# A change to a kernel

A Trainium2 kernel in raw Bass. Each change is traced through the code before it is run; then its result is given, and at the end why.

## The inputs

From the reference program:

~~~python
D_MODEL = 1024
BATCH = 1
SEQ = 256
DEPTH = 1
CHUNK = 64
Q_BLOCK = 128
EPS = 1e-6
FOX_HEADS = 4
FOX_DIM = 128
GDN_HEADS = 4
GDN_DK = 128
GDN_DV = 128
GDN_CONV = 4
SB_HEADS = 4
SB_DIM = 128
MEM_TOKENS = 256
MEM_HEADS = 4
MEM_DIM = 128
D_FF = 2816
FFN_CONV = 3
N_BRANCH = 3
FOX_W = FOX_HEADS * FOX_DIM
GDN_KW = GDN_HEADS * GDN_DK
GDN_VW = GDN_HEADS * GDN_DV
SB_W = SB_HEADS * SB_DIM
MEM_W = MEM_HEADS * MEM_DIM
IN_SPLITS = (
    FOX_W, FOX_W, FOX_W, FOX_HEADS,
    GDN_KW, GDN_KW, GDN_VW, GDN_HEADS, GDN_HEADS, GDN_VW,
    SB_W, SB_W, SB_W,
    N_BRANCH * D_MODEL,
)
N_IN = sum(IN_SPLITS)
RET_WIDTH = D_MODEL // 2
RET_HEADS = 4
RET_HEAD_DIM = RET_WIDTH // RET_HEADS
CONV_WIDTH = D_MODEL - RET_WIDTH
CONV_GROUPS = 8
CONV_K = 3
MIX_WIDTH = RET_WIDTH + CONV_WIDTH
IN_COLS = 4 * RET_WIDTH + 3 * CONV_WIDTH
CHUNK_2 = 128
ROPE_BASE = 10000.0
N_GROUPS = 8
EXPERTS_PER_GROUP = 8
N_EXPERTS = N_GROUPS * EXPERTS_PER_GROUP
TOP_K = 2
MOE_BLOCK = 128
def setup_inputs(seed=0):
    out = dict(first_inputs(seed))
    for name, value in second_inputs(seed + 1).items():
        if name != "x":
            out[name + "_2"] = value
    return out
def setup_inputs(seed=0):
    import zlib
    import numpy as np
    out = dict(_drawn_inputs(seed))
    spreads = {}
    factors = {'fox_qnorm': 5.192,
     'fox_knorm': 7.632,
     'gdn_onorm': 3.56,
     'gate_bias': 8.0,
     'norm_xq': 8.0,
     'norm_mem': 8.0,
     'mq_norm': 8.0,
     'mk_norm': 8.0,
     'ffn_conv_b': 4.565,
     'ret_gn_w_2': 5.577,
     'norm2_w_2': 3.207,
     'router_g_b_2': 8.0,
     'router_e_b_2': 8.0,
     'final_norm_w_2': 2.845}
    for name, (base, spread) in spreads.items():
        noise = np.random.default_rng([zlib.crc32(name.encode()), seed]).standard_normal(out[name].shape)
        drawn = base * np.exp(spread * noise) if base else spread * noise
        out[name] = __import__('jax').numpy.asarray(drawn.astype(out[name].dtype))
    for name, factor in factors.items():
        out[name] = (out[name] * factor).astype(out[name].dtype)
    return out
~~~

## The kernel

This version passes the check below. Parts that the changes do not touch are left out, as marked.

~~~python
from contextlib import ExitStack
import numpy as np
import concourse.bass as bass
from concourse import mybir
ALU = mybir.AluOpType
ACT = mybir.ActivationFunctionType
F32 = mybir.dt.float32
I32 = mybir.dt.int32
BF16 = mybir.dt.bfloat16
F32R = mybir.dt.float32r
AX = mybir.AxisListType.X
P = 128
T = 256
TT = T // P
D = 1024
DC = D // P
H = 4
CHUNK = 64
# ... lines 19 to 26 left out
SCALE = P ** -0.5
# ... lines 28 to 30 left out
UNIT = 2048
RAW = 5
HIGH = 3
def columns(*parts):
    at, n = {}, 0
    for name, width in parts:
        at[name] = slice(n, n + width)
        n += width
    return at, n
C1, NC1 = columns(("ident", P), ("ones", 256), ("inv1024", P), ("eps", 1), ("before", P), ("slots", CAP),
                  ("outranks", E), ("steps", MAXPASS - 1),
# ... lines 42 to 48 stand in the diff
                  ("conv2", 12), ("rows", 3))
# ... lines 50 to 55 stand in the diff
    UNITS += [f"U{_c}" for _c in (2 * _j + 2, 2 * _j + 3) if _c < FC] + [f"D{_j}"]
_d = UNITS.index("D0")
UNITS[_d:_d + 2] = ["U4", "D0"]
UNITS += [f"{_w}{_u}" for _w in ("q2", "k2", "v2", "gc2", "u2", "gb2", "g2", "o20", "o21") for _u in range(2)]
ORDER = {name: n for n, name in enumerate(UNITS)}
def program(nc, c1_in, c2_in, sm_in, rb_in, x_in, mem_in, dense_in, rows_w_in, router_w_in, final_w_in, experts_in, out):
    with ExitStack() as ctx:
        sems = {}
        def sem(name):
            if name not in sems:
                sems[name] = ctx.enter_context(nc.semaphore(name))
            return sems[name]
# ... lines 68 to 70 left out
        psum = ctx.enter_context(nc.psum_tensor("psum", [P, 8, 512], F32))
        warm_out = ctx.enter_context(nc.sbuf_tensor("warm_out", [P, 16], F32))
        last_pass_i = ctx.enter_context(nc.sbuf_tensor("last_pass_i", [P, 1], I32))
        def half(v, w=T):
            return v.rearrange("p (a b) -> p a b", b=w)
# ... lines 76 to 87 left out
        A, FREE = carve("a", 0, ("gdn_qk", H, 2, T), ("gdn_v", H, T), ("kd", 2 * H, 2, P), ("k_in", 2 * H, P),
                        ("k_tail", 2 * H, P), ("eg", H, T))
        RING = FREE
        raw = carve("w", RING, ("raw", RAW, UNIT))[0]["raw"]
# ... lines 92 to 95 left out
        B, LATE = carve("all", RINGS_END, ("c1", C1_EARLY), ("sm", NSM), ("rb", 72), ("c1_late", NC1 - C1_EARLY),
# ... lines 97 to 99 left out
        H_AT = LATE - 3 * DC * T
        h_high, h_low = rounded("h_high", H_AT, DC, T), rounded("h_low", H_AT + DC * T, DC, T)
        AB, _ = carve("a", LATE, ("t", 2 * H, P), ("u", 2 * H, P), ("fox_q", H, T), ("fox_k", H, T), ("fox_v", TT, 512),
# ... lines 103 to 125 left out
        M, _ = carve("m", LATE, ("mem", DC, T), ("hm_hi", DC, T), ("hm_lo", DC, T), ("q", H, T), ("k", H, T), ("v", TT, 512),
# ... lines 127 to 131 left out
        F, _ = carve("f", LATE + DC * T, ("y", 3, 2, T), ("sa", 3, T), ("act", 2, T), ("act_hi", 4, T), ("act_lo", 4, T),
# ... lines 133 to 136 left out
        R, _ = carve("r", LATE, ("cat", DC, T), ("q", H, T), ("k", H, T), ("kraw", H, T), ("v", TT, 512), ("qraw", H, T),
# ... lines 138 to 142 left out
        R_G = LATE + DC * T + 6 * W4
        R_END = -(-_ // 8) * 8
        r_gained = rounded("r_gained_high", R_G, DC, T), rounded("r_gained_low", R_END, DC, T)
# ... lines 146 to 153 left out
        tok_w = carve("y", 0, ("w", D))[0]["w"]
        tok_sq = carve("y", H_AT + 2 * DC * T, ("sq", TT, 4, T))[0]["sq"]
        tok_out = carve("y", H_AT, ("out", TT, D))[0]["out"]
        tok_st = X["r"].rearrange("p a b -> p (a b)")
# ... lines 158 to 166 left out
        class Banks:
            def __init__(self, name, banks):
                self.banks, self.name, self.units = banks, name, {}
            def fill(self, pe, unit):
                n = len(self.units)
                self.units[unit] = n
                b, use = n % len(self.banks), n // len(self.banks)
                if use:
                    pe.wait_ge(sem(f"{self.name}_empty{b}"), use)
                return psum[:, self.banks[b], :]
            def filled(self, ins, unit):
                ins.then_inc(sem(f"{self.name}_full{self.units[unit] % len(self.banks)}"), 1)
# ... lines 179 to 189 left out
            def wait(self, eng, unit):
                n = self.units[unit]
                eng.wait_ge(*self.full(unit))
                return psum[:, self.banks[n % len(self.banks)], :]
            def release(self, eng, unit):
                eng.sem_inc(sem(f"{self.name}_empty{self.units[unit] % len(self.banks)}"), 1)
# ... lines 196 to 198 left out
        aux = Banks("aux", (4, 5, 6, 7))
# ... lines 200 to 223 left out
        def loaded(name):
            n = place(name)
            return sem(f"unit_loaded{n}"), 16 * (1 + len([u for u in UNITS[:ORDER[name]] if place(u) == n]))
# ... lines 227 to 250 left out
        def _(pe):
# ... lines 252 to 261 left out
            HI = (h_high, h_low)
# ... lines 263 to 270 left out
            def unit(name, src=HI, ready=None, order=range(DC), by_chunk=False, between=None):
                w, seen = parts(name, DC), [0]
                ps = half(proj.fill(pe, name))
                for k, i in [(k, i) for k in order for i in range(2)] if by_chunk else [(k, i) for i in range(2) for k in order]:
                    if between and (k, i) == (order[0], 1):
                        between()
                    chunk_ready(ready, k, seen)
                    last = product(ps[:, i, :], chunk_of(w, k, slice(i * P, (i + 1) * P)), chunk_of(src, k, slice(None)),
                                   k == order[0] and not (by_chunk and i), k == order[-1], skip_group_check=by_chunk)
                proj.filled(last, name)
                done[name] = proj.full(name)
            def unit_tok(name, src=HI, between=None):
                w = parts(name, DC)
                ps = half(proj.fill(pe, name))
                for t in range(TT):
                    for k in range(DC):
                        last = product(ps[:, t, :], chunk_of(src, k, slice(t * P, (t + 1) * P)), chunk_of(w, k, slice(None)),
                                       k == 0, k == DC - 1)
                    if t == 0 and between:
                        between()
                proj.filled(last, name)
                done[name] = proj.full(name)
# ... lines 293 to 312 left out
            def total(name):
                pe.wait_ge(sem("group_sums_kept"), NORMS.index(name) + 1)
# ... lines 315 to 322 left out
            def spread(name, roots, width):
                pe.wait_ge(sem("inverted"), HEAD_NORMS.index(name) + 1)
# ... lines 325 to 331 left out
            def unit_in_pieces(name, steps):
# ... lines 333 to 335 left out
                for k in range(DC):
# ... lines 337 to 340 left out
                    pe.wait_ge(sem("gained_low"), gained("mix", k))
# ... lines 342 to 379 left out
            def decay(q):
# ... lines 381 to 492 left out
            def state_o(n):
                t, po = n // 2, CHUNK * (n % 2)
                ps = aux.fill(pe, f"o{n}")
                pe.wait_ge(sem("gdn_vnew"), n + 1)
# ... lines 497 to 500 left out
                for hd in range(H):
                    un = t * H + hd
                    vn = A["vnew"][po:po + CHUNK, hd * P:(hd + 1) * P]
                    last = mm(ps[:, hd * CHUNK:(hd + 1) * CHUNK], vn,
                              A["kd"][po:po + CHUNK, un, 0, po:po + CHUNK], start=(n == 0 and hd == 0),
                              stop=(hd == H - 1), skip_group_check=True)
                aux.filled(last, f"o{n}")
            def state_d(n):
                t, po = n // 2, CHUNK * (n % 2)
                ps = aux.fill(pe, f"dS{n}")
                pe.wait_ge(sem("gdn_vnew"), n + 1)
                for hd in range(H):
                    un = t * H + hd
                    last = mm(ps[:, hd * P:(hd + 1) * P], A["k_tail"][po:po + CHUNK, un, :],
                              A["vnew"][po:po + CHUNK, hd * P:(hd + 1) * P], start=True, stop=True)
                aux.filled(last, f"dS{n}")
# ... lines 517 to 523 stand in the diff
                def middle():
                    for hd in (2 * (lv // 3), 2 * (lv // 3) + 1):
# ... lines 526 to 530 left out
            def gate(b, hf, p):
                unit(f"g{b}{hf}{p}")
            def o_unit(b, hf, p, src, ready):
                unit_o(f"o{b}", 2 * hf + p, src, ready)
            def branch(b, src, ready, steps):
                steps = iter(steps)
                def step():
                    f = next(steps, None)
                    if f:
# ... lines 540 to 547 stand in the diff
                        step()
            branch("a", ya, "ya", [
# ... lines 550 to 634 left out
            def down(j):
# ... lines 636 to 638 left out
                for c, n in sorted(steps, key=lambda step: step[1] // 2) if ends else steps:
                    if n == 0:
                        pe.wait_ge(sem("ffn_act"), 2 * j + c + 1)
                    last = product(down_ps[n // 2][:, n % 2, :], chunk_of(w, c, slice(n * P, (n + 1) * P)),
                                   chunk_of((act_high, act_low), (2 * j + c) % 4, slice(None)),
                                   j == 0 and c == 0 and n % 2 == 0, ends and c == 1, skip_group_check=True)
                    if ends and c == 1 and n % 2:
                        aux.filled(last, f"down{n // 2}")
                    elif not ends and n == DC - 1:
# ... lines 648 to 652 left out
            for c in range(4, FC, 2):
                if c + 2 < FC:
                    up(c + 2)
# ... lines 656 to 675 stand in the diff
                q, k = R["q"][:, hd, :], R["k"][:, hd, :]
                mm(ps[:, 0:T], k[:, 0:P], q, start=True, stop=True)
                aux.filled(mm(ps[:, T:384], k[:, P:T], q[:, P:T], start=True, stop=True), f"rs{hd}")
# ... lines 679 to 681 left out
            pv("ro", 0, "ret_p", R["pt"], R["v"]); pv("ro", 1, "ret_p", R["pt"], R["v"])
            ret_scores(2); ret_scores(3)
            unit("gc21")
            pv("ro", 2, "ret_p", R["pt"], R["v"]); pv("ro", 3, "ret_p", R["pt"], R["v"])
# ... lines 686 to 766 left out
            def add_zeros(n):
                for z in range(n):
                    mm(psum[:, z % 4, 0:P], X["zero"][:, 0:P], X["zero"][:, 0:P], start=False, stop=False,
                       skip_group_check=True)
# ... lines 771 to 779 left out
            def gather(c, bank, i):
                for t in range(TT):
                    last = mm(psum[:, bank, i * P:(i + 1) * P], X["htok"][:, t, c * P:(c + 1) * P],
# ... lines 783 to 787 left out
            def gate_up(i, j, first=False):
                pe.wait_ge(sem(f"gu_loaded{j}"), 16 * GU_PIECES[j] if first else (i + LOADED_BY[j]) * 16)
                for k in range(DC):
                    if first and j == 0 and k % 2 == 0:
                        if k:
                            gather_pair(k // 2 + 1) if k < DC - 2 else None
                        pe.wait_ge(sem("xt_lo_kept" if k < DC // 2 else "xt_hi_kept"), k // 2 % 2 + 1)
# ... lines 795 to 801 stand in the diff
                                  X["xt"][:, k, CAP * j:CAP * (j + 1)],
                                  expert_gu(j, k)[:, :, s * P:(s + 1) * P], start=(k == 0), stop=(k == DC - 1))
                    if first and j == 0 and k in (1, 3, 5):
                        last.then_inc(sem("gate_up"), 1)
                last.then_inc(sem("gate_up"), 1)
            def group_pass(i, first=False):
                pe.wait_ge(sem("placed"), i + 1)
                if first:
# ... lines 810 to 819 left out
                gate_up(i, 0, first)
                gate_up(i, 1, first)
                for j in range(GROUP):
                    q = i * GROUP + (j + 1)
                    if j >= 2:
                        gate_up(i, j, first)
                    if j == 0:
                        pe.wait_ge(sem("places"), i + 1)
                    for t in range(TT):
                        last = nc.tensor.transpose(psum[:, 7, 256 + t * P:256 + (t + 1) * P],
                                                   X["sg"][:, t, j * P:(j + 1) * P], ident)
# ... lines 831 to 837 stand in the diff
                    if first or j >= 2:
                        pe.wait_ge(sem(f"dn_loaded{j}"), (i + DN_PIECES[j]) * 16)
                    for c in range(4):
                        if j == 3 and c == 2:
                            pe.wait_ge(sem("dn_loaded3_hi"), (i + 1) * 16)
                        for s in range(4):
                            last = mm(psum[32 * s:32 * s + 32, 7, 0:256], X["actT"][:, CAP * c:CAP * (c + 1)],
                                      expert_dn[j][:, c, s * T:(s + 1) * T], start=(c == 0), stop=(c == 3))
                        if first and j == 0 and c < 3:
# ... lines 847 to 863 left out
        def _(act):
            chain = [0]
            ac = nc.scalar.activation
            def link(ins):
                chain[0] += 1
                ins.then_inc(sem("act_chain"), 1)
                act.wait_ge(sem("act_chain"), chain[0])
# ... lines 871 to 881 left out
            def keep_sums(name):
                act.wait_ge(sem("group_sums"), NORMS.index(name) + 1)
                ps = psum[:, aux.banks[aux.units[f"ms_{name}"] % len(aux.banks)], :]
                ac(sq[:, 1, :], ps[:, 0:T], ACT.Copy).then_inc(sem("group_sums_kept"), 1)
# ... lines 886 to 895 left out
            def high_parts(name, src, dst):
                for q in range(DC // 2):
                    act.wait_ge(sem("normed"), chunks(name, 2 * q + 1))
                    ac(dst[:, 2 * q:2 * q + 2, :], src[:, 2 * q:2 * q + 2, :], ACT.Copy).then_inc(sem("input_high"), 1)
            def gained_high(name, src, ready, gain, dst, meanwhile=None):
                for k in range(DC):
# ... lines 902 to 905 left out
                    ac(dst[:, k, :], src[:, k, :], ACT.Copy, scale=S_(gain, k)).then_inc(sem("gained_high"), 1)
            w_next = [0]
            def ahead(name, n=HIGH):
                while w_next[0] <= min(ORDER[name] + n, LAST):
                    w = UNITS[w_next[0]]
                    act.wait_ge(*loaded(w))
                    if w_next[0] >= HIGH:
                        act.wait_ge(*done[UNITS[w_next[0] - HIGH]])
                    ac(high(w), raw[:, place(w), :], ACT.Copy).then_inc(sem("w_high"), 1)
                    w_next[0] += 1
# ... lines 916 to 920 left out
            def first_high(name, q):
                n = UNIT // WEIGHT_PIECES[name]
                ac(high(name)[:, q * n:(q + 1) * n], raw[:, place(name), q * n:(q + 1) * n], ACT.Copy).then_inc(sem("w_high"), 1)
            for q in range(4):
                if q % 2 == 0:
                    act.wait_ge(sem(f"x_loaded{q // 2}"), 16)
                for k in range(2 * q, 2 * q + 2):
                    ac(m_gained[0][:, k, :], x[:, k, :], ACT.Copy, scale=S_("norm_mix", k)).then_inc(sem("gained_high"), 1)
                if q % 2 == 0:
                    act.wait_ge(sem("first_half_loaded") if q == 0 else loaded(UNITS[0])[0], 16)
                first_high(UNITS[0], q)
            act.wait_ge(*loaded(UNITS[1]))
            first_high(UNITS[1], 0)
            squares("mix", x, lambda q: (sem(f"x_loaded{q // 2}"), 16))
# ... lines 935 to 945 left out
            for nm, first in (("gq", 0), ("gk", H), ("gv", 2 * H)):
                for u in range(2):
                    if nm == "gv":
                        ps = half(proj.wait(act, f"{nm}{u}"))
                    else:
                        ahead({"gq": "gv1", "gk": f"gz{u}"}[nm], 0)
                        act.wait_ge(sem("up_scaled"), first // 2 + u + 1)
# ... lines 953 to 975 left out
            for hd in range(H):
                act.wait_ge(sem("gdn_silu"), H + hd + 1)
                if hd == 0:
                    act.wait_ge(sem("normed"), chunks("mix"))
# ... lines 980 to 996 left out
            for q in range(2):
                ps = aux.wait(act, f"decay{q}")
# ... lines 999 to 1033 left out
            for t in range(TT):
                ps = aux.wait(act, f"turn_k{t}")
                for hd in range(H):
                    un = t * H + hd
                    ac(A["k_in"][:, un, :], ps[:, hd * P:(hd + 1) * P], ACT.Copy, scale=A["tok"][:, t, 12 + hd:13 + hd])
                    last = ac(A["k_tail"][:, un, :], ps[:, hd * P:(hd + 1) * P], ACT.Copy,
                              scale=A["tok"][:, t, 4 + hd:5 + hd])
# ... lines 1041 to 1057 left out
            def turned(name, hd, buf, n, done):
                ps = aux.wait(act, f"{name}{hd}")
                link(ac(buf[:, hd % 2, 0:n], ps[:, 0:n], ACT.Copy))
                aux.release(act, f"{name}{hd}")
# ... lines 1062 to 1068 stand in the diff
                if n >= 2:
                    act.wait_ge(sem("gate_used"), n - 1)
                for i in range(2):
                    br = "abc".index(b)
                    last = ac(A["gsb"][:, n % 2, i * T:(i + 1) * T], ps[:, i, :], ACT.Sigmoid,
                              bias=S_("gate_b", br * DC + hf * 4 + 2 * p + i))
                link(last)
                proj.release(act, f"g{b}{hf}{p}")
                act.sem_inc(sem("gate"), 1)
                ng[0] += 1
                ahead(f"g{b}{hf}{p}")
# ... lines 1080 to 1097 left out
            def sb_log(hd):
                ps = aux.wait(act, f"sz{hd}")
                if hd >= 2:
                    act.wait_ge(sem("yc"), hd - 1)
                w = A["pt"][:, hd % 2, :]
                if hd == 0:
                    act.wait_ge(sem("ya"), H)
                link(ac(w, ps[:, 0:384], ACT.Abs))
                link(ac(w, w, ACT.Exp, scale=-1.0))
                ac(w, w, ACT.Ln, bias=1.0).then_inc(sem("sb_ln"), 1)
            def sb_exp(hd):
                act.wait_ge(sem("sb_s"), hd + 1)
                ac(A["pt"][:, hd % 2, :], A["s"][:, hd % 2, :], ACT.Exp).then_inc(sem("sb_a"), 1)
            def o_evac(n):
# ... lines 1112 to 1119 stand in the diff
            for hd in range(H):
                ac(sq[:, hd, :], A["gdn_v"][:, hd, :], ACT.Square).then_inc(sem("head_squares"), 1)
            ahead("oc_0")
            root("oss_sum", sq[:, 0, :])
            gates("c", 1, 0); gates("c", 1, 1)
            ahead("oc_1")
            gates("b", 0, 0); gates("b", 0, 1)
            act.wait_ge(*done["oc_1"])
            squares("mem", mem_raw, lambda q: (sem("mem_loaded"), 16), mem_sq)
            gates("b", 1, 0)
            keep_sums("mem")
            gates("b", 1, 1)
# ... lines 1132 to 1166 left out
            def mem_exp(hd):
# ... lines 1168 to 1170 left out
                for t in range(TT):
                    n = TT * hd + t
                    last = ac(M["s"][:, hd % 2, t * T:(t + 1) * T], ps[:, t, :], ACT.Exp, bias=st[:, 2 + t:3 + t],
                              scale=rq[:, n:n + 1], accum_out=st[:, 4 + t:5 + t])
# ... lines 1175 to 1200 left out
            def tap(c):
# ... lines 1202 to 1210 left out
                for g in range(2):
                    ch = g * FC + c
                    last = ac(F["y"][:, c % 3, g, :], ps[:, g, :], ACT.Identity, bias=S_("ffn_b", ch),
                              scale=S_("ffn_conv", 3 * ch + 2))
# ... lines 1215 to 1226 left out
            gained_high("n1", x, added(2), "norm1", r_gained[0])
            squares("n1", x, added(2))
# ... lines 1229 to 1237 stand in the diff
            mean_root("n1")
            ahead("q20")
            turn_raw("q", 1)
            high_parts("n1", R["cat"], h_high)
# ... lines 1242 to 1275 left out
            for hd in range(H):
                ac(sq[:, hd, :], R["qraw"][:, hd, :], ACT.Square).then_inc(sem("head_squares"), 1)
# ... lines 1278 to 1310 left out
            def keep_htok(hf):
                for t in range(TT):
                    ps = proj.wait(act, f"htok{t}{hf}")
                    ac(X["htok"][:, t, hf * 512:(hf + 1) * 512], ps, ACT.Copy,
                       scale=X["count"][:, 22 + t:23 + t]).then_inc(sem("htok"), 1)
# ... lines 1316 to 1319 left out
            for t in range(TT):
                last = ac(X["r"][:, t, 8:16], X["lg"][:, t, 0:8], ACT.Exp, bias=X["r"][:, t, 1:2],
                          scale=X["count"][:, 22 + t:23 + t], accum_out=X["r"][:, t, 2:3])
            last.then_inc(sem("router_exp"), 1)
            act.wait_ge(sem("expert_max"), 1)
            for t in range(TT):
                last = ac(X["r"][:, t, 40:48], X["r"][:, t, 32:40], ACT.Exp, bias=X["r"][:, t, 4:5],
                          scale=X["count"][:, 22 + t:23 + t])
            last.then_inc(sem("router_exp"), 1)
            def keep_xt(q):
                nm = "xt_lo" if q < 2 else "xt_hi"
                act.wait_ge(sem(nm), q % 2 + 1)
                ac(X["xt"][:, 2 * q:2 * q + 2, :], half(psum[:, 4 + q % 2, 0:T], P),
                   ACT.Copy).then_inc(sem(f"{nm}_kept"), 1)
# ... lines 1334 to 1338 left out
            def group_pass(i, first=False):
                if not first:
                    act.wait_ge(sem("xt_lo"), i + 2)
                    ac(X["xt"][:, 0:4, :], half(psum[:, 4, :], P), ACT.Copy).then_inc(sem("xt_lo_kept"), 1)
                for j in range(GROUP):
                    q = i * GROUP + (j + 1)
                    act.wait_ge(sem("gate_up"), q + 3)
                    ac(X["sil"], psum[:, GU_BANK[j % 2], 0:P], ACT.Silu).then_inc(sem("e_silu"), 1)
                    act.wait_ge(sem("scatter"), q)
                    ac(X["scat"], psum[:, 7, 256:512], ACT.Copy).then_inc(sem("scatter_kept"), 1)
                    act.wait_ge(sem("e_turned"), q)
                    ac(X["actT"], psum[:, GU_BANK[j % 2], 256:384], ACT.Copy).then_inc(sem("e_actT"), 1)
# ... lines 1351 to 1357 left out
            for t in range(TT):
# ... lines 1359 to 1364 stand in the diff
            chain = [0]
            def link(ins):
                chain[0] += 1
                ins.then_inc(sem("dve_chain"), 1)
                dve.wait_ge(sem("dve_chain"), chain[0])
            roots = [0]
            def inverse_root(rs):
                roots[0] += 1
                dve.wait_ge(sem("root_ready"), roots[0])
                link(V.reciprocal(rs, rs))
            def inverse_heads(rs):
                inverse_root(rs)
# ... lines 1377 to 1411 left out
            def lows(name, n=0):
                while w_next[0] <= min(ORDER[name] + n, LAST):
                    w = UNITS[w_next[0]]
                    dve.wait_ge(sem("w_high"), pieces(w_next[0]))
                    V.tensor_tensor(low(w), raw[:, place(w), :], high(w).bitcast(F32),
                                    ALU.subtract).then_inc(sem("w_low"), 1)
                    w_next[0] += 1
# ... lines 1419 to 1446 left out
            def conv(nm, u):
# ... lines 1448 to 1450 left out
                for s in (1, 2, 3):
                    for i in range(2):
                        ch = 2 * n + i
                        o = conv_dst(ch)[:, s:T]
                        ins = V.scalar_tensor_tensor(o, ps[:, i, 0:T - s], S_("gdn_conv", 4 * ch + 3 - s), o,
# ... lines 1456 to 1511 left out
            for q in range(2):
                ps = half(aux.wait(dve, f"decay{q}"))
# ... lines 1514 to 1606 left out
            for lv in range(len(LEVELS)):
                pair = (2 * (lv // 3), 2 * (lv // 3) + 1)
# ... lines 1609 to 1621 stand in the diff
                if lv == 1:
                    link(V.memset(A["full_u"], 0.0))
                for hd in pair:
                    if lv % 3 == 0:
                        fnorm(hd)
            for t in range(TT):
# ... lines 1628 to 1635 stand in the diff
                for hd in range(H):
                    o, d = A["state"][:, hd, :], ps[:, hd * P:(hd + 1) * P]
                    if n == 0:
                        last = V.tensor_copy(o, d)
                    else:
                        last = V.scalar_tensor_tensor(o, o, A["eg"][:, hd, (n + 1) * CHUNK - 1:(n + 1) * CHUNK], d,
                                                      ALU.mult, ALU.add)
                link(last)
                aux.release(dve, f"dS{n}")
                dve.sem_inc(sem("gdn_state"), 1)
            def vnew(n):
                t, po = n // 2, CHUNK * (n % 2)
                ps = aux.wait(dve, f"wS{n}")
                link(V.tensor_tensor(half(A["vnew"][po:po + CHUNK, :], P), A["v_in"][po:po + CHUNK, t * H:(t + 1) * H, :],
                                     half(ps[po:po + CHUNK, :], P), ALU.add))
                aux.release(dve, f"wS{n}")
                dve.sem_inc(sem("gdn_vnew"), 1)
            def sb_keep(hd):
                ps = psum[:, 4 + aux.units[f"sz{hd}"] % 4, 0:384]
                s = A["s"][:, hd % 2, :]
                dve.wait_ge(sem("sb_ln"), hd + 1)
                link(V.scalar_tensor_tensor(s, ps, 0.0, A["pt"][:, hd % 2, :], ALU.max, ALU.add))
                V.tensor_tensor(s, s, C("sb_neg"), ALU.mult).then_inc(sem("sb_lk"), 1)
            def sb_masked(hd):
                dve.wait_ge(sem("sb_sum"), hd + 1)
                ps = psum[:, 4 + aux.units[f"sz{hd}"] % 4, 0:384]
                link(V.tensor_tensor(A["s"][:, hd % 2, :], ps, C("sb_mask"), ALU.add))
                aux.release(dve, f"sz{hd}")
                dve.sem_inc(sem("sb_s"), 1)
            ng = [0]
            def mix(b, hf, p):
                n = ng[0]
                u = 2 * hf + p
                ps = proj.wait(dve, f"o{b}{u}")
                dve.wait_ge(sem("gate"), n + 1)
                g = A["gsb"][:, n % 2, :]
                o = A["mixed"][:, 2 * u:2 * u + 2, :].rearrange("p a b -> p (a b)")
                if b == "a":
                    link(V.tensor_tensor(A["tmp2"][:, u, :], ps, g, ALU.mult))
                elif b == "c":
                    link(V.tensor_tensor(A["tmp"], ps, g, ALU.mult))
                    link(V.tensor_tensor(A["tmp2"][:, u, :], A["tmp2"][:, u, :], A["tmp"], ALU.add))
                else:
                    link(V.tensor_tensor(A["tmp"], ps, g, ALU.mult))
                    link(V.tensor_tensor(o, A["tmp2"][:, u, :], A["tmp"], ALU.add))
                    c = slice(2 * u, 2 * u + 2)
                    split(mixed[0][:, c, :], mixed[1][:, c, :], A["mixed"][:, c, :]).then_inc(sem("mixed"), 1)
                proj.release(dve, f"o{b}{u}")
# ... lines 1684 to 1691 stand in the diff
            mix("c", 0, 0); lows("gc11"); mix("c", 0, 1)
            inverse_heads(sq[:, 0, :])
# ... lines 1694 to 1817 left out
            lows("k20")
            normalise("n1", x, R["cat"], "norm1", H_PARTS, meanwhile="k21")
            dve.wait_ge(sem("c2_loaded"), 32)
            for f in ("cosq", "sinq", "cosk", "sink"):
                V.tensor_tensor(R["c2"][:, C2[f]], R["c2"][:, C2[f]], sq[:, 0, :], ALU.mult).then_inc(sem("turns"), 1)
            lows("v20")
            dve.wait_ge(sem("turns"), 4)
            def rotary(nm):
# ... lines 1826 to 1837 stand in the diff
            rotary("k")
            def centre(u):
                dve.wait_ge(sem("ret_vraw"), u + 1)
                for t in range(TT):
                    o = half(R["v"][:, t, u * 256:(u + 1) * 256], P)
# ... lines 1843 to 1889 left out
            def heads_cat(u):
# ... lines 1891 to 1894 left out
                split(cat[0][:, c, :], cat[1][:, c, :], R["cat"][:, c, :]).then_inc(sem("cat"), 2)
# ... lines 1896 to 2011 left out
            def group_pass(i, first=False):
                if not first:
                    dve.wait_ge(sem("xt_hi"), i + 2)
                    V.tensor_copy(X["xt"][:, 4:8, :], half(psum[:, 5, :], P)).then_inc(sem("xt_hi_kept"), 1)
                for j in range(GROUP):
                    q = i * GROUP + (j + 1)
                    dve.wait_ge(sem("e_silu"), q)
                    V.tensor_tensor(X["act"], X["sil"], psum[:, GU_BANK[j % 2], P:2 * P], ALU.mult).then_inc(sem("e_act"), 1)
                    dve.wait_ge(sem("down"), q + 3)
                    V.tensor_copy(X["yb"], psum[:, 7, 0:256]).then_inc(sem("e_y"), 1)
# ... lines 2022 to 2029 left out
            with dve.Fori(1, last_pass + 1) as i:
# ... lines 2031 to 2043 stand in the diff
                c = slice(hf * DC // 2, (hf + 1) * DC // 2)
                sp.dma_start(x[:, c, :], x_in[:, c, :]).then_inc(sem(f"x_loaded{hf}"), 16)
                c = slice(hf * UNIT // 2, (hf + 1) * UNIT // 2)
                sp.dma_start(raw[:, place(UNITS[0]), c], dense_in[0][:, c]).then_inc(
                    sem("first_half_loaded") if hf == 0 else loaded(UNITS[0])[0], 16)
# ... lines 2049 to 2056 left out
            for n, name in enumerate(UNITS):
# ... lines 2058 to 2064 left out
                if n >= RAW:
                    sp.wait_ge(*done[UNITS[n - RAW]])
# ... lines 2067 to 2072 left out
                if name == "U4":
                    sp.wait_ge(*added(0)(3))
                    sp.dma_start(R["c2"], c2_in).then_inc(sem("c2_loaded"), 16)
# ... lines 2076 to 2084 left out
                sp.dma_start(raw[:, place(name), :], dense_in[n]).then_inc(loaded(name)[0], 16)
# ... lines 2086 to 2159 left out
            for j, parts in ((2, ((0, 2 * SLOT, "gu_loaded2"), (2 * SLOT, SLOT, "dn_loaded2"))),
# ... lines 2161 to 2163 left out
                e = sp.snap((last_pass % NG) * GROUP + j)
                for at, n, landed in parts:
# ... lines 2166 to 2174 stand in the diff
    i = np.arange(P)
    c1 = np.zeros((P, NC1), np.float32)
    def put(c, at, name, v):
        c[:, at[name]] = v
    put(c1, C1, "ident", np.eye(P))
    put(c1, C1, "ones", 1.0)
    put(c1, C1, "inv128", 1.0 / P)
    put(c1, C1, "inv1024", 1.0 / D)
    put(c1, C1, "tri", i[:, None] >= i[None, :])
    put(c1, C1, "before", i[:, None] < i[None, :])
    causal = np.where(i[None, :] <= i[:, None], 0.0, NEG)
    put(c1, C1, "fox_mask", np.concatenate([causal, np.zeros((P, P)), causal], 1))
# ... lines 2187 to 2193 left out
    lv = []
    for s in LEVELS:
        lv.append((i[:, None] // (2 * s) == i[None, :] // (2 * s)) & (i[:, None] // s % 2 == 0) & (i[None, :] // s % 2 == 1))
    put(c1, C1, "levels", np.concatenate(lv, 1))
# ... lines 2198 to 2200 left out
    put(c1, C1, "slots", 2 * T + np.arange(CAP)[None, :])
    n = np.arange(E)
    put(c1, C1, "outranks", np.where(n % 8 < n // 8, 0.0, np.finfo(np.float32).tiny)[None, :])
    put(c1, C1, "reset", (np.arange(T) % CHUNK != 0)[None, :])
    put(c1, C1, "steps", CAP * np.arange(1, MAXPASS)[None, :])
# ... lines 2206 to 2222 stand in the diff
        diag = np.where(rel >= 0, np.exp(lg * np.maximum(rel, 0)), 0.0)
        off = np.exp(lg * (rel + P))
        o = C2["decay"].start + hd * 384
        c2[:, o:o + 384] = np.concatenate([diag, off, diag], 1)
    return c1, c2
def kernel(**inputs):
# ... lines 2229 to 2236 left out
    c1, c2 = constants()
    sm = np.zeros((P, NSM), f32)
    def put(name, v):
        sm[:, SM[name]] = v
# ... lines 2241 to 2273 left out
        for hf in range(2):
            lay_all(f"g{b}{hf}", col["gate"][:, bn * D + hf * 512:bn * D + (hf + 1) * 512], 256)
        lay_all(f"o{b}_", a[f"w_o{b}"][0], 512)
    for hf in range(2):
# ... lines 2278 to 2316 left out
~~~

## The check

Each version is built for the chip and then run in the instruction-level simulator with its race detector on. The run must end, and the outputs must be finite and agree with the reference within bounds. A version can fail by a data race, a semaphore race, a deadlock, NaN or inf, wrong values, a read of memory that it has not written, or a refusal by the build. The simulator fills memory that was never written with NaN and refuses most reads of bytes that still belong to an earlier tile.

## Change 1, to the kernel above

~~~diff
--- before.py
+++ after.py
@@ -42,7 +42,7 @@
                   ("inv128", P), ("tri", P), ("fox_mask", 384), ("sb_neg", 384), ("sb_mask", 384), ("chunk_mask", P),
                   ("levels", P * len(LEVELS)), ("sel", H * 256), ("negsel", H * P), ("reset", T))
 C1_EARLY = C1["inv128"].start
-C2, NC2 = columns(("rot", P), ("cosq", T), ("sinq", T), ("cosk", T), ("sink", T), ("decay", H * 384))
+C2, NC2 = columns(("cosq", T), ("sinq", T), ("cosk", T), ("sink", T), ("decay", H * 384))
 SM, NSM = columns(("norm_mix", DC), ("norm_xq", DC), ("norm_mem", DC), ("norm_ffn", DC), ("norm1", DC),
                   ("norm2", DC), ("final", DC), ("fox_q", 1), ("fox_k", 1), ("gdn_o", 1), ("mq", 1), ("mk", 1),
                   ("ret_gn", H), ("gate_b", 3 * DC), ("gdn_conv", 48), ("ffn_conv", 6 * FC), ("ffn_b", 2 * FC),
@@ -50,6 +50,8 @@
 UNITS = [f"{_w}{_u}" for _w in ("gq", "gk", "gv", "gz", "fq", "fk", "fv", "sq", "sk", "sv") for _u in range(2)]
 for _b in "acb":
     UNITS += [f"g{_b}00", f"g{_b}01", f"o{_b}_0", f"g{_b}10", f"g{_b}11", f"o{_b}_1"]
+_d = UNITS.index("oa_0")
+UNITS[_d:_d + 2] = ["ga10", "oa_0"]
 UNITS += [f"{_w}{_u}" for _w in ("out0", "out1", "mk", "mq", "mv", "mo_") for _u in range(2)]
 UNITS += ["U0", "U1"]
 for _j in range(FC // 2):
@@ -517,7 +519,7 @@
             forget_pv = lambda hd: pv("fpv", hd, "fox_pT", A["pt"], A["fox_v"])
             solve_units = (lambda tu: unit("sk1", between=tu), lambda tu: unit_tok("sv0", between=tu),
                            lambda tu: unit_tok("sv1", between=tu), lambda tu: unit("ga00", between=tu),
-                           lambda tu: unit("ga01", between=tu), lambda tu: tu())
+                           lambda tu: unit("ga01", between=tu), lambda tu: unit("ga10", between=tu))
             forget = (fox_scores, fox_turn, forget_pv)
             for lv in range(len(LEVELS)):
                 solve_x(lv)
@@ -540,8 +542,10 @@
                         f()
                 for hf in range(2):
                     for p in range(2):
-                        if b != "a" or hf:
+                        if b != "a":
                             gate(b, hf, p)
+                        elif hf and not p:
+                            gate("a", 1, 1)
                         step()
                     for p in range(2):
                         o_unit(b, hf, p, src, ready)
@@ -656,20 +660,12 @@
                     up(c + 3)
                 down(c // 2)
             pe.wait_ge(sem("c2_loaded"), 32)
-            rot = R["c2"][:, C2["rot"]]
-            def rotate(nm):
-                for q in range(2):
-                    ps = half(aux.fill(pe, f"rot_{nm}{q}"))
-                    pe.wait_ge(sem("raw_qk"), 2 * (nm == "k") + q + 1)
-                    for i in range(2):
-                        last = mm(ps[:, i, :], rot, R[f"{nm}raw"][:, 2 * q + i, :], start=True, stop=True)
-                    aux.filled(last, f"rot_{nm}{q}")
             unit("q20", r_gained, gained_input("n1"), by_chunk=True)
             group_sums("n1")
             unit("q21", r_gained, between=lambda: total("n1"))
-            unit("k20", r_gained); rotate("q"); unit("k21", r_gained)
+            unit("k20", r_gained); unit("k21", r_gained)
             pe.wait_ge(sem("input_low"), quarter("n1", 3))
-            unit_tok("v20"); rotate("k"); unit_tok("v21")
+            unit_tok("v20"); unit_tok("v21")
             def ret_scores(hd):
                 ps = aux.fill(pe, f"rs{hd}")
                 pe.wait_ge(sem("ret_qk"), 2 + hd // 2 + 1)
@@ -795,7 +791,8 @@
                     elif j == 0 and k == DC // 2:
                         pe.wait_ge(sem("xt_hi_kept"), i + 2)
                     if j == 3 and k == DC // 2:
-                        add_zeros(24)
+                        if first:
+                            add_zeros(24)
                         pe.wait_ge(sem("gu_loaded3_hi"), (i + 2) * 16)
                     for s in range(4):
                         last = mm(half(psum[32 * s:32 * s + 32, GU_BANK[j % 2], 0:256], P),
@@ -831,7 +828,7 @@
                     last.then_inc(sem("scatter"), 1)
                     pe.wait_ge(sem("e_act"), q)
                     nc.tensor.transpose(psum[:, GU_BANK[j % 2], 256:384], X["act"], ident).then_inc(sem("e_turned"), 1)
-                    if j == 3:
+                    if j == 3 and first:
                         add_zeros(16)
                     pe.wait_ge(sem("e_actT"), q)
                     pe.wait_ge(sem("scatter_kept"), q)
@@ -1062,7 +1059,7 @@
                 act.sem_inc(sem(done), 1)
             ng = [0]
             def gates(b, hf, p):
-                if hf and not p:
+                if hf and not p and b != "a":
                     ahead(f"o{b}_0")
                 ps = half(proj.wait(act, f"g{b}{hf}{p}"))
                 n = ng[0]
@@ -1112,8 +1109,9 @@
                 ps = aux.wait(act, f"o{n}")
                 link(ac(A["gdn_v"][:, :, n * CHUNK:(n + 1) * CHUNK], half(ps[:, 0:256], CHUNK), ACT.Copy))
                 aux.release(act, f"o{n}")
-            o_evac(0); sb_log(0); sb_log(1); sb_exp(0)
-            gates("a", 1, 0); o_evac(1); sb_exp(1); gates("a", 1, 1)
+            ahead("ga10")
+            o_evac(0); sb_log(0); sb_log(1); gates("a", 1, 0)
+            sb_exp(0); sb_exp(1); ahead("oa_0"); o_evac(1); gates("a", 1, 1)
             sb_log(2); sb_log(3); o_evac(2)
             gates("c", 0, 0); sb_exp(2); sb_exp(3); gates("c", 0, 1)
             o_evac(3)
@@ -1229,9 +1227,11 @@
             ahead(f"D{FC // 2 - 1}")
             def turn_raw(nm, u):
                 ps = proj.wait(act, f"{nm}2{u}")
-                link(ac(R[f"{nm}raw"][:, 2 * u:2 * u + 2, :], half(ps), ACT.Copy))
+                raw, turned = (R[k][:, 2 * u:2 * u + 2, :] for k in (f"{nm}raw", nm))
+                link(ac(raw, half(ps), ACT.Copy))
                 proj.release(act, f"{nm}2{u}")
-                act.sem_inc(sem("raw_qk"), 1)
+                act.dma_start(turned[0:P // 2], raw[P // 2:P]).then_inc(sem(f"turned_{nm}"), 16)
+                act.dma_start(turned[P // 2:P], raw[0:P // 2]).then_inc(sem(f"turned_{nm}"), 16)
             warm(ACT.Sqrt)
             turn_raw("q", 0)
             keep_sums("n1")
@@ -1359,6 +1359,10 @@
                 last = ac(tok_sq[:, t, :, :], psum[:, 0:4, t * T:(t + 1) * T], ACT.Square, accum_out=tok_st[:, t:t + 1])
             link(last)
             ac(tok_st[:, 2:4], tok_st[:, 0:2], ACT.Sqrt, scale=1.0 / D, bias=C("eps")).then_inc(sem("root_ready"), 1)
+            act.wait_ge(sem("tok_factor"), 1)
+            for hf in range(2):
+                c = slice(hf * 512, (hf + 1) * 512)
+                ac(tok_out[:, 1, c], tok_out[:, 1, c], ACT.Copy, scale=tok_st[:, 3:4]).then_inc(sem("result_act"), 1)
         @block.vector
         def _(dve):
             V = nc.vector
@@ -1609,13 +1613,15 @@
                 if lv + 1 < len(LEVELS):
                     dve.wait_ge(*aux.full(f"x{lv}1"))
                     lm(lv + 1)
+                if lv == 5:
+                    lows("oa_0")
                 for hd in pair:
                     if lv % 3 == 0:
                         fmax(hd)
                     elif lv % 3 == 2:
                         fout(hd)
                 if 0 < lv < 5:
-                    lows(("sv1", "ga00", "ga01", "oa_0")[lv - 1])
+                    lows(("sv1", "ga00", "ga01", "ga10")[lv - 1])
                 for nm in ("t", "u"):
                     for c in range(2 if nm == "u" or lv < len(LEVELS) - 1 else 0):
                         solve_sub(lv, c, nm)
@@ -1628,8 +1634,9 @@
                 ps = aux.wait(dve, f"sol_u{t}")
                 link(V.tensor_copy(A["v_in"][:, t * H:(t + 1) * H, :], half(ps, P)))
                 aux.release(dve, f"sol_u{t}")
-            V.tensor_copy(A["vnew"][0:CHUNK, :].rearrange("p (a b) -> p a b", b=P),
-                          A["v_in"][0:CHUNK, 0:H, :]).then_inc(sem("gdn_vnew"), 1)
+                if t == 0:
+                    V.tensor_copy(A["vnew"][0:CHUNK, :].rearrange("p (a b) -> p a b", b=P),
+                                  A["v_in"][0:CHUNK, 0:H, :]).then_inc(sem("gdn_vnew"), 1)
             dve.wait_ge(sem("gdn_w"), 2)
             def state(n):
                 ps = aux.wait(dve, f"dS{n}")
@@ -1684,8 +1691,8 @@
                 dve.sem_inc(sem("gate_used"), 1)
                 ng[0] += 1
             sbout = lambda hd: head_out("spv", hd, yc, "yc")
-            state(0); sb_keep(0); lows("ga10"); lows("ga11"); sb_keep(1); mix("a", 0, 0); vnew(1); mix("a", 0, 1); sb_masked(0)
-            sb_masked(1); lows("oa_1"); state(1); sbout(0); mix("a", 1, 0); lows("gc00"); sbout(1); vnew(2); mix("a", 1, 1)
+            state(0); sb_keep(0); lows("ga11"); mix("a", 0, 0); sb_keep(1); vnew(1); mix("a", 0, 1); sb_masked(0)
+            lows("oa_1"); sb_masked(1); state(1); sbout(0); mix("a", 1, 0); lows("gc00"); sbout(1); vnew(2); mix("a", 1, 1)
             lows("gc01")
             sb_keep(2); sb_keep(3); state(2); sb_masked(2); sb_masked(3); vnew(3); lows("oc_0"); sbout(2); sbout(3)
             lows("gc10")
@@ -1826,12 +1833,11 @@
                 cos, sin = (R["c2"][:, C2[f"{f}{nm}"]].rearrange("p (a b) -> p a b", a=1).broadcast_to([P, 2, T])
                             for f in ("cos", "sin"))
                 for q in range(2):
-                    ps = half(aux.wait(dve, f"rot_{nm}{q}"))
+                    dve.wait_ge(sem(f"turned_{nm}"), 64)
                     raw, o = R[f"{nm}raw"][:, 2 * q:2 * q + 2, :], R[nm][:, 2 * q:2 * q + 2, :]
-                    V.tensor_tensor(o, ps, sin, ALU.mult)
+                    V.tensor_tensor(o, o, sin, ALU.mult)
                     link(V.tensor_tensor(raw, raw, cos, ALU.mult))
                     link(V.tensor_tensor(o, o, raw, ALU.add))
-                    aux.release(dve, f"rot_{nm}{q}")
                     dve.sem_inc(sem("ret_qk"), 1)
             rotary("q")
             lows("gc20")
@@ -2031,13 +2037,18 @@
                 group_pass(i)
             dve.wait_ge(sem("moe_done"), 1)
             dve.wait_ge(sem("final_w_loaded"), 16)
-            inverse_root(tok_st[:, 2:4])
             for t in range(TT):
                 for hf in range(2):
                     c = slice(hf * 512, (hf + 1) * 512)
-                    V.scalar_tensor_tensor(half(tok_out[:, t, c]), psum[:, 2 * hf:2 * hf + 2, t * T:(t + 1) * T],
-                                           tok_st[:, 2 + t:3 + t], half(tok_w[:, c]), ALU.mult, ALU.mult).then_inc(
-                                               sem("result"), 1)
+                    last = V.tensor_tensor(half(tok_out[:, t, c]), psum[:, 2 * hf:2 * hf + 2, t * T:(t + 1) * T],
+                                           half(tok_w[:, c]), ALU.mult)
+            link(last)
+            inverse_root(tok_st[:, 2:4])
+            dve.sem_inc(sem("tok_factor"), 1)
+            for hf in range(2):
+                c = slice(hf * 512, (hf + 1) * 512)
+                V.tensor_scalar(tok_out[:, 0, c], tok_out[:, 0, c], tok_st[:, 2:3], None, ALU.mult).then_inc(
+                    sem("result"), 1)
         @block.sync
         def _(sp):
             for hf in range(2):
@@ -2166,9 +2177,9 @@
                     load_part(e, at, n, E_W[f"all{j}"][:, at:at + n], landed)
             sp.wait_ge(sem("gate_up"), last_pass * GROUP + (GROUP + 3))
             sp.dma_start(tok_w, final_w_in).then_inc(sem("final_w_loaded"), 16)
-            for q in range(4):
-                sp.wait_ge(sem("result"), q + 1)
-                o = (slice(None), q // 2, slice(q % 2 * 512, (q % 2 + 1) * 512))
+            for hf, t in ((0, 0), (0, 1), (1, 0), (1, 1)):
+                sp.wait_ge(sem("result_act" if t else "result"), hf + 1)
+                o = (slice(None), t, slice(hf * 512, (hf + 1) * 512))
                 sp.dma_start(out[o], tok_out[o]).then_inc(sem("stored"), 16)
             sp.wait_ge(sem("stored"), 64)
 def constants():
@@ -2206,17 +2217,14 @@
     put(c1, C1, "eps", EPS)
     c2 = np.zeros((P, NC2), np.float32)
     hf = P // 2
-    rot = np.zeros((P, P))
-    rot[i[:hf] + hf, i[:hf]] = -1.0
-    rot[i[:hf], i[:hf] + hf] = 1.0
-    put(c2, C2, "rot", rot)
+    sign = np.where(i < hf, -1.0, 1.0)[:, None]
     inv = (np.float32(10000.0) ** (-np.arange(hf, dtype=np.float32) / np.float32(hf))).astype(np.float32)
     ang = (np.arange(T, dtype=np.float32)[None, :] * inv[:, None]).astype(np.float32)
     cos, sin = np.tile(np.cos(ang), (2, 1)), np.tile(np.sin(ang), (2, 1))
     put(c2, C2, "cosq", cos * SCALE)
-    put(c2, C2, "sinq", sin * SCALE)
+    put(c2, C2, "sinq", sign * sin * SCALE)
     put(c2, C2, "cosk", cos)
-    put(c2, C2, "sink", sin)
+    put(c2, C2, "sink", sign * sin)
     for hd in range(H):
         lg = np.log1p(-(2.0 ** (-5.0 - hd)))
         rel = (i[None, :] - i[:, None]).astype(np.float64)
~~~

### Trace

1. The hunks, in order.
- C2 loses `rot`, 128 columns.
- UNITS swaps `oa_0` and `ga10`.
- PE computes `ga10` at solve level 5, and branch a then issues only `ga11`.
- PE drops `rotate`: four aux fills and the `raw_qk` waits.
- In the group pass, `add_zeros` now runs only when `first`.
- ACT's gates and exps are reordered, and `ahead` calls move.
- `turn_raw` issues two DMAs per half, on `turned_q` or `turned_k`.
- The end splits the final scaling between ACT and DVE, with `tok_factor`, `result` and `result_act`.
- DVE moves `lows`, copies `vnew` inside the `t == 0` trip, and reorders `mix` and `sb_keep`.
- `rotary` reads the DMA result.
- SP's output order changes, and constants carry a sign in `sin`.

2. UNITS. Number ga00=0, ga01=1, ga10=2, oa_0=3, ga11=4, oa_1=5, gc00=6, gc01=7. PE consumes ga00, ga01, ga10, then oa0/oa1 from oa_0, ga11, then oa2/oa3. That is list order. `loaded`, `place` and `done` go by name. Most of the host packing lines are left out.

3. Does DVE wait for a high part that ACT never makes? At levels 1 to 4 `lows` reaches sv1, 0, 1, 2, the same positions as before. Level 5 adds `lows("oa_0")`, position 3. `ahead` needs `done` of position 0 for it, which PE gives at level 3. The ACT call that reaches 3 (`ahead("ga00")` in gates a00) stands in left-out lines, so its place against level 5 is not visible. After the solve, `ahead("ga10")` reaches 5 and waits for `done` of ga10. PE produces that at level 5 from the low part made at level 4. SP's load of oa_1 waits only for `done` of position 0. `lows("ga11")` and `lows("oa_1")` are then served.

4. Middle trip. ACT: o_evac(0), sb_log(0), sb_log(1), gates a10. The last has n=2 and waits `gate_used` >= 1. DVE gives that in mix a00, which now precedes sb_keep(1). mix a00 needs oa0 from PE and `gate` >= 1. Could PE need sb_keep(1) before oa0? The steps of branch a are left out; no printed line shows such a wait. sb_exp(0) follows DVE's sb_masked(0). sb_exp(1) follows lows("oa_1") and sb_masked(1), and oa_1's high part exists. `ahead("oa_0")` reaches 6 after PE's oa1, and DVE asks for gc00 only after sbout(0). gates a11 waits `gate_used` >= 2 from mix a01, and its `ahead` reaches 7 for gc01. `gsb` slot 0 is rewritten only after its first use.

5. Proj banks. If proj has the four banks outside aux, ga10 takes sv0's bank, oa0 sv1's, oa1 ga00's, ga11 ga01's, oa2 ga10's and oa3 oa0's. ACT releases ga10 before oa2 can matter, and `Banks` computes the counts. The bank list of proj is left out.

6. `vnew` copy. At t=0, `link` has closed the write of `v_in` blocks 0..3, exactly the ones copied. `gdn_vnew` still gets one increment, so state_o(0) sees 1 and vnew(1) makes 2.

7. The rotation. The old product gave out[i] = -raw[i+64] for i<64 and out[i+64] = raw[i]. The DMAs put raw[64:128] on 0..63 and raw[0:64] on 64..127, and the new `sign` is -1 on 0..63. Values agree. `link` completes ACT's write of `raw` before both DMAs are issued. Two halves of two DMAs make 4 x 16 = 64, and `dve.wait_ge(sem(f"turned_{nm}"), 64)` needs every increment. Partial counts cannot satisfy it. The same wait protects `raw` from the in-place cosine multiply. The Trainium skill says a full count means that the data landed.

8. Are the DMA's target bytes free? R q begins at LATE+2048, which overlaps F's `y`. Unit q20 takes chunks of x gained after `added(2)`, so the FFN activations were consumed before it filled. k follows later. The copies are SBUF to SBUF on ACT's hardware queue. `carve` also takes `R["c2"]` as a plain DMA target, and a float32r destination is made by `rounded`; no dtype change shows.

9. Removed aux fills. There are four between ms_n1 and rs0, and aux has four banks, so later bank numbers stay and use counts drop by one. The four DVE releases go as well, so the counts balance. `rs0` still waits `ret_qk`.

10. `add_zeros` adds zero with start=False in banks 0 to 3; skipping it changes no sum and carries no increment.

11. The end. DVE's first pass multiplies PSUM banks 0..3 by `tok_w` into `tok_out` after `moe_done` and `final_w_loaded`. Do its writes strike ACT's squares? `tok_out` covers H_AT..H_AT+2048 and `tok_sq` begins at H_AT+4096, so they are disjoint. Formerly `root_ready` also held DVE until ACT had finished reading PSUM. Now both engines may read banks 0..3 at the same time. The Trainium skill's PSUM page says that ScalarE and VectorE reads of one bank and quadrant collide on silicon, read against read included. The values have no writer at that time, so there is no data hazard in the ordinary sense. The printed code also has both engines call `aux.wait` on `decay{q}` and take the same bank, though lines that might order them are left out. Whether the simulator's detector refuses two readers stays open.

12. The scale. `link(last)` completes the fourth product; VectorE's queue is strict FIFO. `inverse_root` waits `root_ready` and links the reciprocal; only then does `tok_factor` rise. ACT scales row block 1 with `tok_st[:, 3:4]` and DVE scales block 0 with column 2. `result` and `result_act` each reach 2, and SP waits hf+1 on each, for 64 on `stored`. The factor order is mathematically unchanged, with one extra rounding placement. `tensor_scalar` with a [P,1] operand is legal on VectorE.

13. Weighing. The riskiest new access is the pair of unsynchronised PSUM reads at the end, which alters no data and which a detector of conflicting writes would let by. Next is the hidden order around `lows("oa_0")` and mix a00. The new DMA traffic is closed by the wait for 64, and the final scaling by `tok_factor`. The forecast is a pass, with a bank conflict as the main alternative.

Verdict before the run: it passes the check (chance of passing: 62 in 100).

### Result

The version failed with a data race.

~~~text
PsumBankConflict: PSUM bank conflict (core 0): DVE READ(psum) and the earlier Activation READ(psum) both use PSUM bank 0, partitions 0-31, and nothing orders them: the earlier instruction is Activation instruction #711 and engine DVE is only synchronized with Activation instructions through #708.
Prior Instruction I-8416 : ACT Activation out=[dt.float32@y_sq_167_set+1024:[[2048, 128], [1, 1024]], dt.float32@x_r_150_set+1:[[128, 128], [1, 1]]] in=[dt.float32@psum_set+256:[[4096, 128], [512, 4], [1, 256]], 0, 1, 0] func=ActivationFunctionType.Square  update:S[act_chain]++1
Current Instruction I-10342 : DVE TensorTensor wait:S[final_w_loaded]>=16 out=[dt.float32@y_out_168_set:[[2048, 128], [1, 512]]] in=[dt.float32@psum_set:[[4096, 128], [512, 2], [1, 256]], dt.float32@y_w_166_set:[[1024, 128], [1, 512]]] op=AluOpType.mult 
~~~

## Trying a fix

Step 11 found it: Activation #711 is the `t` = 1 `ACT.Square`, reading `psum_set+256`; I-10342 is DVE's first product, synchronized only through #708. DVE must wait for both squares; an extra count on `root_ready` before `ACT.Sqrt` supplies that without a new semaphore.

~~~diff
--- before.py
+++ after.py
@@ -1359,4 +1359,5 @@
                 last = ac(tok_sq[:, t, :, :], psum[:, 0:4, t * T:(t + 1) * T], ACT.Square, accum_out=tok_st[:, t:t + 1])
             link(last)
+            act.sem_inc(sem("root_ready"), 1)
             ac(tok_st[:, 2:4], tok_st[:, 0:2], ACT.Sqrt, scale=1.0 / D, bias=C("eps")).then_inc(sem("root_ready"), 1)
             act.wait_ge(sem("tok_factor"), 1)
@@ -2038,4 +2039,6 @@
             dve.wait_ge(sem("moe_done"), 1)
             dve.wait_ge(sem("final_w_loaded"), 16)
+            roots[0] += 1
+            dve.wait_ge(sem("root_ready"), roots[0])
             for t in range(TT):
                 for hf in range(2):
~~~

`link(last)` completes both squares before the extra `root_ready` increment, so all four products follow the PSUM reads. `roots[0]` rises once for that count and again in `inverse_root`, which therefore still waits for the Sqrt. That later increment comes from the same engine after the counted one, so the first wait is not raced. The remaining risk is a left-out user of the `root_ready` count, or a fault in the final scaling or values that the stop hid. Chance of passing: 88 in 100.

The patched version passed the check.

The pass confirms that the extra `root_ready` count orders all four products after both squares and leaves no fault that the check sees; the patched version was not run on a chip. It cures the fault without surplus order, since each square reads all four banks. It gives up the products' overlap with the squares, but keeps the one with the Sqrt and the split scaling.

## Why change 1 failed

The deciding rule is in the message, and the Trainium skill's PSUM page agrees: two engines on one bank and quadrant conflict, reads against reads included, even at different columns.

Before the change `inverse_root(tok_st[:, 2:4])` stood before the loop, and its wait was met only by a Sqrt issued after `link(last)`.

A run on a chip could go wrong too: the page measures such collisions as error 1004 with mostly wrong read data, if the reads overlap in time.

The trace in hindsight. Step 11 found the pair and the lost guard, and cited the right rule. It then left open whether "the simulator's detector refuses two readers". The check as printed names data races without mentioning PSUM banks, but the page that the step cited counts reads against reads, so two unordered readers of one bank were to be treated as a fault.

Step 13 turned the open question into a pass: the pair "alters no data", and a detector "of conflicting writes would let by". The first contradicts the page, where colliding readers mostly get wrong data. The second was assumed from nothing printed.

Step 12's "one extra rounding placement" is also loose: both forms multiply twice, only in another order. The split scaling of step 12 and the rotation, zero-matmul and unit-order changes of steps 2 to 10 remain in the patched version; its pass shows no fault in them that the check sees.

To carry over. When work is moved ahead of a semaphore wait, list every PSUM bank and quadrant that the wait also kept apart from another engine. Count read against read, and different columns of one bank, as conflicts.
